# A change to a kernel

A Trainium2 kernel in raw Bass. Each change is traced through the code before it is run; then its result is given, and at the end why.

## The inputs

From the reference program:

~~~python
D_MODEL = 1024
BATCH = 1
SEQ = 256
DEPTH = 1
CHUNK = 64
Q_BLOCK = 128
ATT_HEADS = 8
ATT_HEAD_DIM = 64
ATT_WIDTH = ATT_HEADS * ATT_HEAD_DIM
IDX_HEADS = 8
IDX_DIM = 64
TOPK_MAX = 256
REL_BUCKETS = 32
REL_MAX_DIST = 1024
CONV_CH = 512
CONV_WIDTH = 31
N_BRANCH = 2
PEER_HEADS = 8
N_KEYS = 128
N_EXPERTS = N_KEYS * N_KEYS
PEER_QDIM = 256
PEER_HALF = PEER_QDIM // 2
PEER_TOPK = 16
PEER_TOKEN_BLOCK = 128
PLE_DIM = 256
EPS = 1e-6
IN_WIDTHS = (ATT_WIDTH, ATT_WIDTH, ATT_WIDTH, IDX_HEADS * IDX_DIM, IDX_DIM, IDX_HEADS, 2 * CONV_CH, N_BRANCH * D_MODEL)
IN_TOTAL = 3 * ATT_WIDTH + IDX_HEADS * IDX_DIM + IDX_DIM + IDX_HEADS + 2 * CONV_CH + N_BRANCH * D_MODEL
CTX_LEN = 256
GRID_W = 64
D_MIX = D_MODEL
D_CONV = D_MIX // 2
D_RWKV = D_MIX - D_CONV
RWKV_HEAD = 64
RWKV_HEADS = D_RWKV // RWKV_HEAD
W_LORA = 64
A_LORA = 64
G_LORA = 128
N_DIR = 2
D_FF = ((8 * D_MODEL // 3 + 127) // 128) * 128
PROJ = 3 * D_CONV + 3 * D_RWKV + W_LORA + A_LORA + G_LORA
def setup_inputs(seed=0):
    out = dict(first_inputs(seed))
    for name, value in second_inputs(seed + 1).items():
        if name != "x":
            out[name + "_2"] = value
    return out
def setup_inputs(seed=0):
    import zlib
    import numpy as np
    out = dict(_drawn_inputs(seed))
    spreads = {}
    factors = {'rel_bias': 3.026,
     'b_gate': 5.868,
     'q_norm_g': 3.935,
     'k_norm_g': 4.287,
     'conv_ln_b': 3.869,
     'ple_norm_g': 6.212,
     'ctx_2': 8.0,
     'c_ctx_2': 8.0,
     'ada_b_2': 4.541,
     'rw_w0_2': 3.631,
     'rw_w_up_2': 8.0,
     'rw_a0_2': 2.868,
     'rw_k_k_2': 24.172,
     'rw_k_a_2': 8.0,
     'rw_ln_g_2': 5.931,
     'rw_ln_b_2': 64.0,
     'ffn_conv_b_2': 40.77,
     'norm2_g_2': 3.113}
    for name, (base, spread) in spreads.items():
        noise = np.random.default_rng([zlib.crc32(name.encode()), seed]).standard_normal(out[name].shape)
        drawn = base * np.exp(spread * noise) if base else spread * noise
        out[name] = __import__('jax').numpy.asarray(drawn.astype(out[name].dtype))
    for name, factor in factors.items():
        out[name] = (out[name] * factor).astype(out[name].dtype)
    return out
~~~

## The kernel

This version passes the check below. Parts that the changes do not touch are left out, as marked.

~~~python
from contextlib import ExitStack
import math
import numpy as np
import concourse.bass as bass
from concourse import mybir
F32 = mybir.dt.float32
U32 = mybir.dt.uint32
ALU = mybir.AluOpType
ACT = mybir.ActivationFunctionType
AX_X = mybir.AxisListType.X
P = 128
T = 256
TB = T // P
D = 1024
DC = D // P
AH = 8
HD = 64
AW = AH * HD
CONV_CH, TAPS = 512, 31
# ... lines 20 to 22 left out
REL_BUCKETS, REL_MAX = 32, 1024
# ... lines 24 to 27 left out
DFF = ((8 * D // 3 + 127) // 128) * 128
FC = DFF // P
GW = 64
GR = T // GW
CH = 64
NCH = T // CH
RC = 512 // P
DECAY_SCALE = math.exp(-0.5)
EPS, GN_EPS = 1e-6, 64e-5
HIDE = -1e30
# ... lines 38 to 51 stand in the diff
        at += n
# ... lines 53 to 56 left out
    at, out = 0, {}
# ... lines 58 to 62 left out
    cols, n = const_columns()
    out = np.zeros((P, n), np.float32)
    def put(name, a):
        at, w = cols[name]
        out[:, at:at + w] = a
# ... lines 68 to 90 left out
    half = REL_BUCKETS // 2
# ... lines 92 to 98 left out
def weight_tiles(dram):
    order = []
    def tile(name, *parts, width=512):
        order.append((name, width, parts))
    def part(w, k0, kc, c0, n, at=0):
        return (w[k0 * P:(k0 + kc) * P, c0:c0 + n].rearrange("(k p) n -> p k n", p=P), kc, at, n)
# ... lines 105 to 114 left out
    for i in range(2):
        tile(f"att_out{i}", part(dram["w_att_out"], 0, CC, 512 * i, 512))
    for i in range(2):
# ... lines 118 to 125 stand in the diff
    tile("ctx_lora", part(w, 0, DC, LORA0, 128), width=128)
# ... lines 127 to 142 left out
def build(nc, dram, out_dram):
# ... lines 144 to 146 left out
    tile_at = {name: i for i, (name, _, _) in enumerate(tiles)}
    with ExitStack() as ctx:
        sems = {}
        def S(name):
            if name not in sems:
                sems[name] = ctx.enter_context(nc.semaphore(name))
            return sems[name]
        def whole(handle, shape):
            return handle[tuple(slice(0, n) for n in shape)]
        def sb(name, shape, dt=F32):
            return whole(ctx.enter_context(nc.sbuf_tensor(name, shape, dt)), shape)
        class Steps:
            def __init__(self, eng, name):
                self.eng, self.sem, self.n = eng, S(name), 0
            def run(self, ins):
                ins.then_inc(self.sem, 1)
                self.n += 1
            def settle(self, behind=0):
                if self.n > behind:
                    self.eng.wait_ge(self.sem, self.n - behind)
            def link(self, ins):
                self.run(ins)
                self.settle()
        const = sb("const", [P, n_const])
        small = sb("small", [P, n_small])
        ring = sb("weights", [P, WSLOTS, 4096])
        xres = sb("xres", [P, TB, D])
# ... lines 174 to 179 stand in the diff
            return const[0:p, at:at + n]
        def C(name, i=0, n=1):
            at = SC[name][0] + i
            return small[:, at:at + n]
        G = [whole(ctx.enter_context(nc.psum_tensor(f"gemm{i}", [P, 1024], F32)), [P, 1024]) for i in range(2)]
# ... lines 185 to 188 left out
            def take(self, n, dt=F32):
                a = arena[:, self.at:self.at + n]
                self.at += n
                assert self.at <= ARENA, self.at
                return a if dt == F32 else a.bitcast(dt)
# ... lines 194 to 204 left out
        mixT = chunks(DC)
        toep = r.take(AH * T).rearrange("p (s t) -> p s t", s=AH)
        toepf = r.take(AH * T)
# ... lines 208 to 223 left out
        biasm = r.take(AH * T)
# ... lines 225 to 231 stand in the diff
        dots = r.take(8).rearrange("p (g n) -> p g n", g=2)
        gelu = r.take(8).rearrange("p (g n) -> p g n", g=2)
        acts = r.take(8).rearrange("p (g n) -> p g n", g=2)
# ... lines 235 to 251 stand in the diff
        gbc = r.take(D)
        r = rest
# ... lines 254 to 270 left out
        a2 = actT.rearrange("p c t -> p (c t)")
# ... lines 272 to 275 left out
            def tile(flat=None):
                a = r.take(1024) if flat is None else flat
                return a.rearrange("p (c t) -> p c t", c=RC)
# ... lines 279 to 309 left out
            def take(self, n, dt=F32):
                if self.at < after_rows < self.at + n:
                    self.at = hold
                return Region.take(self, n, dt)
# ... lines 314 to 317 left out
        gup = r.take(512)
# ... lines 319 to 325 left out
        fgbc = r.take(D)
        assert r.at <= after_rows
        r = Region(after_mod)
# ... lines 329 to 335 stand in the diff
        x_back = Scan()
        x_back.full, x_back.tiles, x_back.wide, x_back.group = x_m.full, x_m.tiles, x_m.wide, x_m.group
        x_back.k, x_back.kk, x_back.v, x_back.vtok, x_back.r = x_m.k, x_m.kk, x_m.v, x_m.vtok, x_m.r
        x_back.lora, x_back.pc, x_back.MT, x_back.N = x_m.lora, x_m.pc, x_m.MT, x_m.N
        x_back.Q, x_back.yT = x_m.Q, x_m.yT
        slot = [ring[:, tile_at[name] % WSLOTS, :].rearrange("p (i n) -> p i n", i=4) for name in ("x_cx", "x_cb")]
# ... lines 342 to 349 left out
        ctok = Region(after_mod + 1024).take(TB * D).rearrange("p (b n) -> p b n", b=TB)
        cnormed = ctx_m.N.rearrange("p d q c n -> p (d q c n)").rearrange("p (b n) -> p b n", b=TB)
        def bc(ap, *shape):
            while len(ap.shape) < len(shape):
                ap = ap.unsqueeze(len(ap.shape))
            return ap.to_broadcast(list(shape))
        n_parts = [0, 0]
        landed_at = []
        for i, (_, _, parts) in enumerate(tiles):
# ... lines 359 to 368 left out
                    sp.wait_ge(S("tile_done"), i - WSLOTS + 1)
# ... lines 370 to 374 left out
        def pe_tile(pe, name, buffer=True):
            i = tile_at[name]
            _, width, parts = tiles[i]
            pe.wait_ge(S(f"landed{i % WSLOTS}"), landed_at[i])
            if buffer and i >= 2:
                pe.wait_ge(S(f"freed{i % 2}"), i // 2)
            kc = parts[0][1]
            return ring[:, i % WSLOTS, 0:kc * width].rearrange("p (k n) -> p k n", n=width), G[i % 2]
# ... lines 383 to 389 left out
            mm.then_inc(S("tile_done"), 1)
# ... lines 391 to 397 left out
            mm.then_inc(S("tile_done"), 1)
        def product(eng, name, chunks=4):
            i = tile_at[name]
            eng.wait_ge(S("tile_done"), i + 1)
            return G[i % 2]
        def freed(name):
            return S(f"freed{tile_at[name] % 2}")
        def feat(ps, n=4):
# ... lines 406 to 411 stand in the diff
        def act_norm(act, tag, src, dst, col, ready=(), gain=False):
            blocks = TB if tag == "n6" else 1
            for b in range(blocks):
                for name, v in ready:
                    act.wait_ge(S(name), v if blocks == 1 else b + 1)
                nc.scalar.activation(dst[:, b, :], src[:, b, :], ACT.Square,
                                     accum_out=stat[:, col + b:col + b + 1]).then_inc(S("norm_squares"), 1)
            act.wait_ge(S("norm_squares"), so_far(tag, TB, TB))
            nc.scalar.activation(stat[:, col + 2:col + 4], stat[:, col:col + 2], ACT.Sqrt, scale=1.0 / D,
                                 bias=K("eps")).then_inc(S("norm_root"), 1)
            if not gain:
                act.wait_ge(S("norm_recip"), so_far(tag, 1, 1))
                nc.scalar.activation(dst[:, 0, :], src[:, 0, :], ACT.Copy,
                                     scale=stat[:, col + 4:col + 5]).then_inc(S("normed_ok"), 1)
        def dve_norm(dve, steps, tag, src, dst, col, gain=None, ready=()):
            if tag != "n6":
                for name, v in ready:
                    dve.wait_ge(S(name), v)
                nc.vector.tensor_tensor_reduce(dst[:, 1, :], src[:, 1, :], src[:, 1, :], 1.0, 0.0, ALU.mult, ALU.add,
                                               stat[:, col + 1:col + 2]).then_inc(S("norm_squares"), 1)
            dve.wait_ge(S("norm_root"), so_far(tag, 1, 1))
            nc.vector.reciprocal(stat[:, col + 4:col + 6], stat[:, col + 2:col + 4]).then_inc(S("norm_recip"), 1)
            dve.wait_ge(S("norm_recip"), so_far(tag, 1, 1))
            for b in range(TB) if gain is not None else (1,):
                r_ = stat[:, col + 4 + b:col + 5 + b]
                if gain is None:
                    ins = nc.vector.tensor_scalar(dst[:, b, :], src[:, b, :], r_, None, ALU.mult)
                else:
                    ins = nc.vector.scalar_tensor_tensor(dst[:, b, :], src[:, b, :], r_, gain, ALU.mult, ALU.mult)
                ins.then_inc(S("normed_ok"), 1)
        def pe_turn(pe, tag, src, banks, ready=()):
# ... lines 443 to 479 left out
        def pe_project(pe):
# ... lines 481 to 495 left out
            for b in range(TB):
                for k in range(DC):
                    mm = nc.tensor.matmul(out[:, 512 + b * AH:512 + (b + 1) * AH], actT[:, k, b * P:(b + 1) * P],
# ... lines 499 to 505 stand in the diff
            mm.then_inc(S("toep_pe"), 1)
# ... lines 507 to 526 left out
                mm = nc.tensor.matmul(AUX[:, 0, 0:T], K("conv_mean"), ycv[:, c, :], start=(c == 0), stop=(c == CC - 1))
# ... lines 528 to 531 left out
                mm = nc.tensor.matmul(AUX[:, 1, 0:T], K("conv_mean"), ysq[:, c, :], start=(c == 0), stop=(c == CC - 1))
# ... lines 533 to 574 left out
        def act_first(act):
            act.wait_ge(S("const_in"), 16)
            act_norm(act, "n1", xres, normed, 0, ready=[("x_in", 16)])
            act.wait_ge(S("small_in"), 16)
# ... lines 579 to 584 stand in the diff
                nc.scalar.copy(qk[:, 2 * g:2 * g + 2, :], toks(product(act, name))).then_inc(freed(name), 1)
            act.wait_ge(freed("k"), tile_at["k"] // 2 + 1)
            act.wait_ge(freed("q"), tile_at["q"] // 2 + 1)
# ... lines 588 to 635 left out
        def dve_first(dve, st):
            st.run(nc.vector.memset(upad[:, :, 0:TAPS - 1], 0.0))
            dve_norm(dve, st, "n1", xres, normed, 0, ready=[("x_in", 16)])
# ... lines 639 to 644 stand in the diff
            dve.wait_ge(freed("glu_a"), tile_at["glu_a"] // 2 + 1)
            st.settle()
            for j in range(TAPS):
                for c in range(CC):
                    w = C("conv_w", c * TAPS + j)
                    src = upad[:, c, j:j + T]
# ... lines 651 to 655 left out
            st.settle()
            dve.sem_inc(S("conv_y"), 1)
# ... lines 658 to 663 stand in the diff
            nc.vector.tensor_tensor(qk4, qk4, bc(qks, P, 4 * AH, HD), ALU.mult).then_inc(S("qk_n"), 1)
# ... lines 665 to 667 left out
            for b in range(TB):
# ... lines 669 to 684 left out
                for i in range(TOPK // 8):
                    src = score[:, 0:n] if i == 0 else work[:, b, 0:n]
# ... lines 687 to 689 left out
                st.link(nc.vector.tensor_scalar(work[:, b, 0:n], work[:, b, 0:n], TAKEN / 3, HIDE,
                                                ALU.is_gt, ALU.mult))
# ... lines 692 to 697 stand in the diff
            for b in range(TB):
# ... lines 699 to 704 stand in the diff
                                                work[:, b, 0:n].unsqueeze(1).to_broadcast([P, AH, n]), ALU.add))
# ... lines 706 to 712 left out
                st.link(nc.vector.tensor_reduce(ssum, logit[:, :, 0:n], AX_X, ALU.add))
# ... lines 714 to 736 stand in the diff
        def wait_freed(eng, name):
            eng.wait_ge(freed(name), tile_at[name] // 2 + 1)
        CONST_HEAD = KC["flip"][0]
        def sp_start(sp):
            sp.dma_start(xres, dram["x"].rearrange("(b p) d -> p b d", p=P)).then_inc(S("x_in"), 16)
            sp.dma_start(const[:, 0:CONST_HEAD], dram["const"][:, 0:CONST_HEAD]).then_inc(S("const_in"), 16)
            sp.dma_start(small[:, :], dram["small"]).then_inc(S("small_in"), 16)
        def pool_first(pool):
# ... lines 745 to 756 stand in the diff
        GROUPS = 2 * TURNS + 1
# ... lines 758 to 765 left out
        def turn_slots(b, t, first=0, count=RING):
            for k in range(first, first + count):
                n = NSEL * b + k
# ... lines 769 to 774 stand in the diff
            pe_turn(pe, "n2", normed, aux)
            turned(pe, "n2")
            pe.wait_ge(S("keys_in"), 16)
            for i in range(QUARTERS + 1):
                if i < QUARTERS:
                    pe_features(pe, f"peer_q{i}", actT)
                if i:
                    wait_freed(pe, f"peer_q{i - 1}")
                    for b in range(TB):
                        if i > 2:
                            pe.wait_ge(S("sc_cp"), TB * (i - 3) + b + 1)
                        for g in range(4 * i - 4, 4 * i):
                            mm = nc.tensor.matmul(AUX[:, score_bank(i - 1, b), (g % 4) * P:(g % 4 + 1) * P],
                                                  qpT[:, g, b * P:(b + 1) * P], keysT[:, g, :], start=True, stop=True)
# ... lines 789 to 795 stand in the diff
                    nc.scalar.copy(qpT[:, 4 * i:4 * i + 4, :], feat(product(act, f"peer_q{i}"))).then_inc(
# ... lines 797 to 809 left out
            yield
# ... lines 811 to 824 stand in the diff
                nc.vector.tensor_copy(actT[:, 2 * i:2 * i + 2, :],
# ... lines 826 to 990 left out
        def dve_ple(dve, st):
            dve_norm(dve, st, "n3", xres, normed, 16, ready=[("sums_read", TB)])
            copy_turned(dve, "n3", aux, lambda c: C("ple_g", c), None, actT, 1)
            for i in range(2):
                cols = slice(512 * i, 512 * (i + 1))
# ... lines 996 to 999 left out
        def pe_ple(pe):
            pe_turn(pe, "n3", normed, aux, ready=[("sums_read", TB)])
            turned(pe, "n3")
            for i in range(2):
# ... lines 1004 to 1010 stand in the diff
                    freed(f"ple_proj{i}"), 1)
            yield
# ... lines 1013 to 1131 stand in the diff
                e += [f"X{n}"] + ([f"ST{n}"] if n < SOLVE_LEVELS - 1 else []) + ([f"S{n}"] if n < SOLVE_LEVELS - 2 else [])
# ... lines 1133 to 1200 left out
        def wait_solves(pe, m, pair):
            for g in range(2):
                for who in ("dve", "act"):
# ... lines 1204 to 1210 stand in the diff
            elif m.apart:
# ... lines 1212 to 1327 left out
        def pe_pair(pe, m, t, d, j):
# ... lines 1329 to 1359 left out
            for n in range(SOLVE_LEVELS):
                for g in range(2):
                    bk = banks_of(full, g)
                    AT, A, _, X = m.group[g][:4]
# ... lines 1364 to 1404 left out
        def act_pair(act, m, t, d, j):
            full, pair = m.full, 2 * d + j
            sv_ = Solve(act, full)
            for g in range(2):
                X = m.group[g][3]
# ... lines 1410 to 1417 left out
            for g in range(2):
                X = m.group[g][3]
# ... lines 1420 to 1440 left out
        def dve_pair(dve, st, m, t, d, j):
# ... lines 1442 to 1462 left out
            for n in range(SOLVE_LEVELS):
                for g in range(2):
                    X = m.group[g][3]
# ... lines 1466 to 1529 left out
        def pe_ctx_in(pe):
# ... lines 1531 to 1536 stand in the diff
                for c in range(n_chunks):
                    for k in range(DC):
                        mm = nc.tensor.matmul(out[:, c * T:(c + 1) * T], w[:, k, c * P:(c + 1) * P], actT[:, k, :],
                                              start=(k == 0), stop=(k == DC - 1))
                        if c == n_chunks - 1 and k == DC - 1:
                            mm.then_inc(S("tile_done"), 1)
                        n += 1
                        if n % 12 == 0:
# ... lines 1545 to 1551 stand in the diff
            yield
            yield
            nc.scalar.copy(ctx_m.k, feat(product(act, "ctx_k"))).then_inc(freed("ctx_k"), 1)
# ... lines 1555 to 1560 left out
        def act_lora(act, m, t, name):
            ps = product(act, name)
            nc.scalar.activation(m.lora[0:64, 0, :], ps[0:64, 0:T], ACT.Tanh)
            if m.full:
# ... lines 1565 to 1571 stand in the diff
        back = {}
# ... lines 1573 to 1593 left out
        def act_x_in(act):
# ... lines 1595 to 1597 left out
            def take(name, dst):
                nc.scalar.copy(dst, feat(product(act, name))).then_inc(freed(name), 1)
# ... lines 1600 to 1608 left out
            take("x_cc", ucc[:, :, 1:T + 1])
# ... lines 1610 to 1616 stand in the diff
            copy_turned(dve, "n4", aux, gain, shift, actT, 1)
# ... lines 1618 to 1671 left out
            out_steps(pairs[TB * RC:]).then_inc(S("tile_done"), 1)
# ... lines 1673 to 1679 left out
        def pe_chain_x(pe):
            steps = pe_chain(pe, x_m, "x")
            next(steps)
# ... lines 1683 to 1689 stand in the diff
            mm.then_inc(S("rgate_pe"), 1)
# ... lines 1691 to 1694 left out
                st.run(nc.vector.scalar_tensor_tensor(m.x[:, c, :], m.r[:, c, :], C("r_k", c), m.k[:, c, :],
                                                      ALU.mult, ALU.mult))
# ... lines 1697 to 1706 left out
                st.run(nc.vector.tensor_scalar(m.x[:, c, :], m.x[:, c, :], C("ln_b", c), None, ALU.add))
# ... lines 1708 to 1727 left out
                st.run(nc.vector.scalar_tensor_tensor(m.yT[:, c, :], m.yT[:, c, :], C("ln_g", c), m.x[:, c, :],
                                                      ALU.mult, ALU.add))
# ... lines 1730 to 1743 left out
        def pe_ff(pe):
# ... lines 1745 to 1749 left out
            for i in range(n_tiles):
# ... lines 1751 to 1755 left out
                for k, b in whole_tile:
# ... lines 1757 to 1760 left out
                    if f == FC - 1 or i < n_tiles - 1 and (k, b) == whole_tile[-1]:
                        mm.then_inc(S("tile_done"), 1)
        def act_ff(act):
            act_norm(act, "n5", xres, normed, 40, ready=[("rw_out_ok", 2)])
# ... lines 1765 to 1771 stand in the diff
                if i >= 2:
# ... lines 1773 to 1777 left out
                for c in range(2):
                    nc.scalar.activation(fsil[:, at + c, :], facc[:, at + c, :], ACT.Silu,
                                         bias=C("ffn_b", 2 * i + c)).then_inc(S("fsil_ok"), 1)
# ... lines 1781 to 1811 left out
        def dve_end(dve, st):
            last = f"down{(FC + 3) // 4 - 1}"
            for b in range(TB):
                dve.wait_ge(S("tile_done"), tile_at[last] + 1 + b)
# ... lines 1816 to 1822 stand in the diff
        def sp_end(sp):
            for b in range(TB):
                sp.wait_ge(S("normed_ok"), so_far("n6", TB, b + 1))
                sp.dma_start(out_dram[b * P:(b + 1) * P, :], normed[:, b, :]).then_inc(S("out"), 16)
# ... lines 1827 to 1850 left out
        beside = [select_stage(b, q) for b in range(TB) for q in range(QUARTERS) if b or q]
# ... lines 1852 to 1869 stand in the diff
                    pieces[-1].append((i, k))
# ... lines 1871 to 1943 left out
def kernel(**inputs):
# ... lines 1945 to 1947 left out
    def cols(v):
        return np.ascontiguousarray(v).reshape(-1, P).T
    C_, n_small = small_columns()
    small = np.zeros((P, n_small), np.float32)
    def put(name, v):
        at, n = C_[name]
        small[:, at:at + n] = v
# ... lines 1955 to 1969 left out
    for name, key in (("k_k", "rw_k_k_2"), ("k_a", "rw_k_a_2"), ("r_k", "rw_r_k_2"), ("ln_g", "rw_ln_g_2"),
# ... lines 1971 to 1977 stand in the diff
        "small": small,
# ... lines 1979 to 1983 left out
# ... lines 1984 to 1995 stand in the diff
    nc = bacc.Bacc("TRN2", target_bir_lowering=False, num_devices=1)
    dram = {k: nc.dram_tensor("in_" + k, v.shape, F32, kind="ExternalInput").ap() for k, v in arrays.items()}
# ... lines 1998 to 2001 left out
~~~

## The check

Each version is built for the chip and then run in the instruction-level simulator with its race detector on. The run must end, and the outputs must be finite and agree with the reference within bounds. A version can fail by a data race, a semaphore race, a deadlock, NaN or inf, wrong values, a read of memory that it has not written, or a refusal by the build. The simulator fills memory that was never written with NaN and refuses most reads of bytes that still belong to an earlier tile. The race detector takes semaphore waits and drains, with what follows from them, as order. Queue order serves between TensorE's matmuls and transposes, except in the row-tile case below; on another engine it does not order a compute instruction's write after an earlier compute instruction's read, whatever the distance. It also counts as data races, when nothing orders them, two engines on one PSUM bank and 32-partition quadrant, reads included; two matmuls from different row tiles of one tiling mode into one bank and quadrant; and two Pool instructions in which different Q7 cores both read or both write the same 16 partitions, the cores being counted from each operand's start partition. A wait on an engine's compute instruction covers its earlier compute instructions. Most reads of SBUF or PSUM bytes last written under another tensor's name are refused, padding included.

## Change 1, to the kernel above

~~~diff
--- before.py
+++ after.py
@@ -38,14 +38,15 @@
 TAKEN = -3e38
 SOLVE_LEVELS = int(math.log2(CH))
 RING = 6
+ADA_SLOTS = 4
 WSLOTS = 2
-ARENA = 35584
+ARENA = 35488
 Q0, K0, V0, QI0, KI0, WI0, GLU0, GATE0 = 0, 512, 1024, 1536, 2048, 2112, 2120, 3144
 CB0, CC0, CX0, R0, K20, V20, LORA0 = 0, 512, 1024, 1536, 2048, 2560, 3072
 def small_columns():
     widths = dict(attn_g=8, ple_g=8, norm1_g=8, norm2_g=8, q_g=1, k_g=1, conv_b=4, conv_ln_g=4,
                   conv_ln_b=4, b_gate=16, conv_w=4 * TAPS, ada_b=48, short_w=12, w0=8, a0=8, k_k=4,
-                  k_a=4, r_k=4, ln_g=4, ln_b=4, ffn_w=9 * FC, ffn_b=FC, c=16)
+                  k_a=4, r_k=4, ln_g=4, ln_b=4, ffn_w=9 * FC, ffn_b=FC)
     at, out = 0, {}
     for name, n in widths.items():
         out[name] = (at, n)
@@ -118,8 +119,6 @@
         tile(f"mix_out{i}", part(dram["w_out"], 0, DC, 512 * i, 512))
     for i in range(4):
         tile(f"peer_q{i}", part(dram["w_peer_q"], 0, DC, 512 * i, 512))
-    for i in (0, 1, 2, 3, 6, 7, 8, 9, 4, 5, 10, 11):
-        tile(f"ada{i}", part(dram["ada_w"], 0, DC, 512 * i, 512))
     w = dram["w_in_2"]
     tile("ctx_k", part(w, 0, DC, K20, 512))
     tile("ctx_v", part(w, 0, DC, V20, 512))
@@ -174,6 +173,9 @@
         actT = sb("actT", [P, DC, T])
         normed = sb("normed", [P, TB, D])
         stat = sb("stat", [P, 64])
+        modT = sb("mod", [P, 6 * DC, 2])
+        scaleT = sb("mod_scale", [P, 3, DC])
+        onemka = sb("onemka", [P, RC])
         arena = sb("arena", [P, ARENA])
         def K(name, p=P):
             at, n = KC[name]
@@ -225,7 +227,9 @@
         hbias = biasm[0:AH, 0:3 * P]
         onehot = biasm[0:REL_BUCKETS, 3 * P:6 * P]
         relb = biasm[0:REL_BUCKETS, 6 * P:6 * P + AH]
+        adaw = r.take(ADA_SLOTS * D).rearrange("p (i k) -> p i k", i=ADA_SLOTS)
         assert r.at <= ARENA - 3072
+        silu_c = normed
         r = Region()
         eidx = r.take(TB * NSEL, U32).rearrange("p (b n) -> p b n", b=TB)
         gate = r.take(TB * NSEL).rearrange("p (b n) -> p b n", b=TB)
@@ -235,17 +239,12 @@
         diag = r.take(8 * P).rearrange("p (g n) -> p g n", g=8)
         rows = r.take(RING * 2 * D).rearrange("p (g n) -> p g n", g=RING)
         after_rows = r.at
-        modT = r.take(4 * DC * 2).rearrange("p (g n) -> p g n", n=2)
-        scaleT = r.take(3 * DC).rearrange("p (g n) -> p g n", g=3)
         carry = r.take(512)
-        onemka = r.take(RC)
         loraup = r.take(2 * 512).rearrange("p (d n) -> p d n", d=2)
         gatebc = r.take(2 * D).rearrange("p (g n) -> p g n", g=2)
         hold = r.at
-        cpad = r.take(32 * DC).rearrange("p (k n) -> p k n", n=32)
         after_mod = r.at
         qpT = chunks(16)
-        modrow = qpT.rearrange("p c t -> p (c t)")[:, 0:1024]
         rest = r
         r = Region(ARENA - 3072)
         keysT = r.take(2 * PH * NK).rearrange("p (g n) -> p g n", g=2 * PH)
@@ -329,7 +328,6 @@
         pT = r.take(512).rearrange("p (k t) -> p k t", k=2)
         pproj = r.take(2048).rearrange("p (b n) -> p b n", b=TB)
         sgate = Region(after_rows - 3072).take(2048).rearrange("p (b n) -> p b n", b=TB)
-        cbc = a2[:, 0:1024].rearrange("p (k n) -> p k n", k=DC)
         ctx_m.tiles, ctx_m.wide = ("ctx_k", "ctx_lora", "ctx_v"), G
         x_m.tiles = ("x_k", "x_lora", "x_v")
         x_m.wide = [AUX[:, 2 * i:2 * i + 2, :].rearrange("p i n -> p (i n)") for i in range(2)]
@@ -406,6 +404,13 @@
             return ps[:, 0:n * T].rearrange("p (c t) -> p c t", c=n)
         def toks(ps):
             return ps[:, :].rearrange("p (b n) -> p b n", b=TB)
+        ACT_LOADS = ("lora", "ctx", "pT", "gup", "fg")
+        def act_load(act, name, dst, src):
+            if ACT_LOADS.index(name):
+                act.wait_ge(S("act_load"), 16 * ACT_LOADS.index(name))
+            act.dma_start(dst, src).then_inc(S("act_load"), 16)
+        def act_loaded(name):
+            return 16 * (ACT_LOADS.index(name) + 1)
         NORM_ORDER = ("n1", "n2", "nc", "n3", "n4", "n5", "n6")
         def so_far(tag, per_norm, n):
             return NORM_ORDER.index(tag) * per_norm + n
@@ -499,7 +504,7 @@
                                           w[:, k, P:P + AH], start=(k == 0), stop=(k == DC - 1))
             mm.then_inc(S("tile_done"), 1)
         def pe_attention(pe):
-            pe.wait_ge(S("toep_in"), 16)
+            pe.wait_ge(S("rel_in"), 64)
             turned(pe, "n1")
             for i in range(4):
                 mm = nc.tensor.matmul(aux[i], K("flip"), toepf[:, 512 * i:512 * (i + 1)], start=True, stop=True)
@@ -579,6 +584,8 @@
             act.wait_ge(S("rel_pe"), 1)
             nc.scalar.copy(hbias, AUX[0:AH, 0, 0:3 * P]).then_inc(S("rel_cp"), 1)
             copy_turned(act, "n1", aux, lambda c: C("attn_g", c), None, actT, 0)
+            act.wait_ge(S("c_in"), 16)
+            nc.scalar.activation(silu_c, silu_c, ACT.Silu).then_inc(S("silu_c"), 1)
             act.wait_ge(S("const_rest"), 16)
             nc.scalar.activation(sg, feat(product(act, "glu_g")), ACT.Sigmoid).then_inc(freed("glu_g"), 1)
             for g, name in enumerate(("q", "k")):
@@ -639,6 +646,11 @@
             dve.wait_ge(S("small_in"), 16)
             copy_turned(dve, "n1", aux, lambda c: C("attn_g", c), None, actT, 1)
             dve.wait_ge(S("const_rest"), 16)
+            mod = dve_modulation(dve, st)
+            def some(n):
+                for _ in range(n):
+                    next(mod, None)
+            some(6)
             ps = feat(product(dve, "glu_a"))
             dve.wait_ge(freed("glu_g"), tile_at["glu_g"] // 2 + 1)
             nc.vector.tensor_tensor(upad[:, :, TAPS - 1:], ps, sg, ALU.mult).then_inc(freed("glu_a"), 1)
@@ -658,6 +670,7 @@
             dve.wait_ge(S("qk_sq"), 1)
             nc.vector.tensor_reduce(qks, qksq.rearrange("p g (h d) -> p (g h) d", d=HD), AX_X,
                                     ALU.add).then_inc(S("qk_ss"), 1)
+            some(10)
             dve.wait_ge(S("qk_rt"), 1)
             st.link(nc.vector.reciprocal(qks, qks))
             qk4 = qk.rearrange("p g (h d) -> p (g h) d", d=HD)
@@ -692,6 +705,7 @@
             dve.wait_ge(S("cv_mean"), 1)
             st.link(nc.vector.tensor_tensor(ycv, ycv, AUX[:, 0:1, 0:T].to_broadcast([P, CC, T]), ALU.subtract))
             nc.vector.tensor_tensor(ysq, ycv, ycv, ALU.mult).then_inc(S("cv_sq"), 1)
+            some(8)
             dve.wait_ge(S("cv_rt"), 1)
             st.link(nc.vector.reciprocal(lnr, lnr))
             nc.vector.tensor_tensor(ycv, ycv, lnr.unsqueeze(1).to_broadcast([P, CC, T]), ALU.mult).then_inc(S("cv_n"), 1)
@@ -699,6 +713,7 @@
                 n = P * (b + 1)
                 if b:
                     dve.wait_ge(S("pt_pe"), b)
+                    some(2)
                 off = T - n
                 dve.wait_ge(S("toep_cp"), 1)
                 st.link(nc.vector.tensor_tensor(bias8[:, :, 0:n], toep[:, :, off:off + n],
@@ -714,23 +729,31 @@
                 st.link(nc.vector.reciprocal(ssum, ssum))
                 nc.vector.tensor_tensor(logit[:, :, 0:n], logit[:, :, 0:n], bc(ssum, P, AH, n),
                                         ALU.mult).then_inc(S("lg_n"), 1)
+            some(7)
+            st.settle()
             for i in range(2):
+                if i:
+                    some(3)
                 dve.wait_ge(freed("gate2"), tile_at["gate2"] // 2 + 1)
                 dve.wait_ge(freed("gate3"), tile_at["gate3"] // 2 + 1)
                 nc.vector.tensor_tensor(mixT[:, 4 * i:4 * i + 4, :], feat(product(dve, f"conv_out{i}")),
                                         gates[:, DC + 4 * i:DC + 4 * i + 4, :], ALU.mult).then_inc(
                                             freed(f"conv_out{i}"), 1)
             for i in range(2):
+                some(3)
                 nc.vector.tensor_tensor(ysq, feat(product(dve, f"att_out{i}")), gates[:, 4 * i:4 * i + 4, :],
                                         ALU.mult).then_inc(freed(f"att_out{i}"), 1)
                 dve.wait_ge(freed(f"att_out{i}"), tile_at[f"att_out{i}"] // 2 + 1)
                 nc.vector.tensor_tensor(mixT[:, 4 * i:4 * i + 4, :], mixT[:, 4 * i:4 * i + 4, :], ysq,
                                         ALU.add).then_inc(S("mix_ok"), 2)
                 dve.wait_ge(S("mix_ok"), 2 * i + 2)
-            add_product(dve, "mix_out", "x1")
+            some(10)
+            add_product(dve, "mix_out", "x1", between=lambda: some(6 * DC + 2 * DC))
         bias8 = biasm.rearrange("p (s t) -> p s t", s=AH)
-        def add_product(dve, name, tag):
+        def add_product(dve, name, tag, between=None):
             for i in range(2):
+                if i and between:
+                    between()
                 dst = xres[:, :, 512 * i:512 * (i + 1)]
                 nc.vector.tensor_tensor(dst, toks(product(dve, f"{name}{i}")), dst, ALU.add).then_inc(
                     freed(f"{name}{i}"), 1)
@@ -745,12 +768,35 @@
             pool.dma_start(relb, dram["rel_bias"]).then_inc(S("rel_in"), 16)
             pool.dma_start(onehot, dram["onehot"]).then_inc(S("rel_in"), 16)
             pool.wait_ge(S("rel_cp"), 1)
-            pool.dma_start(scratch, hbias).then_inc(S("scr"), 16)
-            pool.wait_ge(S("scr"), 16)
+            pool.dma_start(scratch, hbias).then_inc(S("rel_in"), 16)
+            pool.wait_ge(S("rel_in"), 48)
             overlap = bass.AP(scratch.tensor, 0, [[1, P], [3 * P, AH], [1, T]])
-            pool.dma_start(toepf.rearrange("p (s t) -> p s t", s=AH), overlap).then_inc(S("toep_in"), 16)
+            pool.dma_start(toepf.rearrange("p (s t) -> p s t", s=AH), overlap).then_inc(S("rel_in"), 16)
             pool.dma_start(keysT, dram["keysT"]).then_inc(S("keys_in"), 16)
             pool.dma_start(gbc, dram["ffn_norm_g"].partition_broadcast(P)).then_inc(S("gbc_in"), 16)
+            pool.wait_ge(S("turn_pe"), so_far("n1", DC // 2, DC // 2))
+            pool.dma_start(silu_c.rearrange("p n k -> p (n k)"), dram["cc"].partition_broadcast(P)).then_inc(S("c_in"), 16)
+            for j in range(6 * DC):
+                if j >= ADA_SLOTS:
+                    pool.wait_ge(S("ada_used"), j - ADA_SLOTS + 1)
+                pool.dma_start(adaw[:, j % ADA_SLOTS, :], dram["ada_wT"][j * P:(j + 1) * P, :]).then_inc(
+                    S(f"ada_in{j % ADA_SLOTS}"), 16)
+        def dve_modulation(dve, st):
+            dve.wait_ge(S("silu_c"), 1)
+            for j in range(6 * DC):
+                slot = j % ADA_SLOTS
+                dve.wait_ge(S(f"ada_in{slot}"), 16 * (j // ADA_SLOTS + 1))
+                both = j < 2 * DC
+                for n in range(2 if both else 1):
+                    rest = (1.0, 0.0, ALU.mult, ALU.add, modT[:, j, n:n + 1])
+                    w, c = adaw[:, slot, :], silu_c[:, n, :]
+                    if n == both:
+                        nc.vector.tensor_tensor_reduce(w, w, c, *rest).then_inc(S("ada_used"), 1)
+                    else:
+                        product_ = mixT[:, 4 * (j % 2):4 * (j % 2) + 4, :].rearrange("p c t -> p (c t)")
+                        st.settle(1)
+                        st.run(nc.vector.tensor_tensor_reduce(product_, w, c, *rest))
+                    yield
         scratch = nc.dram_tensor("bias_rows", (AH, 3 * P), F32, kind="Internal").ap()
         GROUP = RING // 2
         TURNS, REST = divmod(NSEL, RING)
@@ -769,6 +815,7 @@
                 yield k, n % RING, t * RING + n, t + n // RING + 1
         QUARTERS = 4
         SELECT_PIECES = 5
+        SELECT_TURNS = 20
         def score_bank(quarter, b):
             return 2 * (quarter % 2) + b
         def pe_queries(pe):
@@ -789,7 +836,7 @@
                         mm.then_inc(S("sc_pe"), 1)
         def act_queries(act):
             wait_freed(act, "mix_out0")
-            act_norm(act, "n2", xres, normed, 8, ready=[("dve_mixed", 1)], gain=True)
+            act_norm(act, "n2", xres, normed, 8, ready=[("dve_mixed", 1), ("ada_used", 6 * DC)], gain=True)
             copy_turned(act, "n2", aux, None, None, actT, 0)
             for i in range(QUARTERS + 1):
                 if i < QUARTERS:
@@ -811,14 +858,26 @@
         def dve_queries(dve, st):
             wait_freed(dve, "mix_out0")
             wait_freed(dve, "mix_out1")
-            st.link(nc.vector.memset(cpad, 0.0))
-            dve.sem_inc(S("cpad_zero"), 1)
-            wait_freed(dve, "mix_out0")
-            wait_freed(dve, "mix_out1")
             dve.sem_inc(S("dve_mixed"), 1)
             dve.wait_ge(S("gbc_in"), 16)
             dve_norm(dve, st, "n2", xres, normed, 8, gain=gbc)
             copy_turned_plain(dve, "n2")
+            for part, n in ((slice(0, 2 * DC), 2), (slice(2 * DC, 6 * DC), 1)):
+                dst = modT[:, part, 0:n]
+                bias = C("ada_b", part.start, part.stop - part.start)
+                st.run(nc.vector.tensor_tensor(dst, dst, bc(bias, P, part.stop - part.start, n), ALU.add))
+            st.settle()
+            for g, first, n, gain in NORMS.values():
+                ins = nc.vector.scalar_tensor_tensor(scaleT[:, g, :], modT[:, first + DC:first + 2 * DC, n], 1.0,
+                                                     C(gain, 0, DC), ALU.add, ALU.mult)
+            ins.then_inc(S("mod_ok"), 1)
+            st.run(nc.vector.tensor_scalar(onemka, C("k_a", 0, RC), -1.0, 1.0, ALU.mult, ALU.add))
+            for g, first in enumerate((2 * DC, 5 * DC)):
+                diag8 = gatebc[:, g, :].rearrange("p (c n) -> p c n", c=DC)
+                ins = nc.vector.tensor_tensor(diag8, K("ident").unsqueeze(1).to_broadcast([P, DC, P]),
+                                              modT[:, first:first + DC, 0:1].to_broadcast([P, DC, P]), ALU.mult)
+                ins.then_inc(S("gdiag_ok"), 1)
+            st.settle()
         def copy_turned_plain(dve, tag):
             for i in (1, 3):
                 dve.wait_ge(S("turn_pe"), so_far(tag, DC // 2, i + 1))
@@ -1004,7 +1063,7 @@
                 pe_tokens(pe, f"ple_gate{i}", actT)
         def act_ple_proj(act):
             act.wait_ge(S("cdone"), 1)
-            act.dma_start(pT, dram["pT"].rearrange("(k p) t -> p k t", p=P)).then_inc(S("pT_in"), 16)
+            act_load(act, "pT", pT, dram["pT"].rearrange("(k p) t -> p k t", p=P))
             yield
             for i in range(2):
                 nc.scalar.copy(pproj[:, :, 512 * i:512 * (i + 1)], toks(product(act, f"ple_proj{i}"))).then_inc(
@@ -1013,119 +1072,38 @@
         def pe_ple_proj(pe):
             yield
             pe.wait_ge(S("cdone"), 1)
-            pe.wait_ge(S("pT_in"), 16)
+            pe.wait_ge(S("act_load"), act_loaded("pT"))
             for i in range(2):
                 pe_tokens(pe, f"ple_proj{i}", pT)
             yield
-        FEAT_TILES = (0, 1, 2, 3, 6, 7, 8, 9)
-        GATE_TILES = (4, 5, 10, 11)
-        MOD_STEP = 6
-        MOD_PIECES = 1 + len(FEAT_TILES) * DC // MOD_STEP
-        GATE_PIECES = 2 + len(GATE_TILES) * DC // MOD_STEP
-        NORMS = dict(x1=(0, 0, 0, "norm1_g"), ctx=(1, 0, 1, "norm1_g"), x2=(2, 2 * DC, 0, "norm2_g"))
+        NORMS = dict(x1=(0, 0, 0, "norm1_g"), ctx=(1, 0, 1, "norm1_g"), x2=(2, 3 * DC, 0, "norm2_g"))
         def act_modulation(act):
             wait_freed(act, "mix_out1")
-            act.dma_start(loraup, dram["lora_up"].rearrange("d p n -> p d n")).then_inc(S("lora_in"), 16)
-            act.wait_ge(S("cpad_zero"), 1)
-            nc.scalar.activation(cpad[:, :, 0:2], C("c", 0, 2 * DC).rearrange("p (n k) -> p k n", n=2),
-                                 ACT.Silu).then_inc(S("silu_c"), 1)
-        def pe_modulation(pe):
-            pe.wait_ge(S("silu_c"), 1)
-            wait_freed(pe, "peer_q2")
-            wait_freed(pe, "peer_q3")
-            n = 0
-            for at, i in enumerate(FEAT_TILES):
-                w, _ = pe_tile(pe, f"ada{i}", buffer=False)
-                h, s_ = divmod(at, 4)
-                for k in range(DC):
-                    mm = nc.tensor.matmul(G[0][32 * s_:32 * s_ + 32, 512 * h:512 * h + 512], cpad[:, k, :], w[:, k, :],
-                                          start=(k == 0), stop=(k == DC - 1), tile_position=(0, 32 * s_))
-                    if k == DC - 1:
-                        mm.then_inc(S("tile_done"), 1)
-                    n += 1
-                    if n % MOD_STEP == 0:
-                        yield
-            yield
-        def act_mod_turn(act):
-            act.wait_ge(S("tile_done"), tile_at["ada9"] + 1)
-            nc.scalar.copy(modrow, G[0]).then_inc(S("modrow_ok"), 1)
-            yield
-            act.wait_ge(S("modt_pe"), 1)
-            for h in range(2):
-                cols = G[1][:, 512 * h:512 * h + 512].rearrange("p (c s n) -> p c s n", c=4, s=4)[:, :, :, 0:2]
-                nc.scalar.copy(modT[:, 16 * h:16 * h + 16, :].rearrange("p (s c) n -> p c s n", s=4),
-                               cols).then_inc(S("modt_ok"), 1)
-            act.wait_ge(S("modt_ok"), 2)
-            for slot in range(2):
-                act.sem_inc(S(f"freed{slot}"), len(FEAT_TILES) // 2)
-            yield
-        def pe_mod_turn(pe):
-            yield
-            pe.wait_ge(S("modrow_ok"), 1)
-            for h in range(2):
-                for c in range(4):
-                    mm = nc.tensor.transpose(G[1][:, 512 * h + c * P:512 * h + (c + 1) * P],
-                                             modrow[:, 512 * h + c * P:512 * h + (c + 1) * P], K("ident"))
-            mm.then_inc(S("modt_pe"), 1)
-            yield
-        def dve_mod_turn(dve, st):
-            yield
-            dve.wait_ge(S("modt_ok"), 2)
-            for half in range(2):
-                dst = modT[:, 16 * half:16 * half + 16, :]
-                st.run(nc.vector.tensor_tensor(dst, dst, bc(C("ada_b", 24 * half, 16), P, 16, 2), ALU.add))
-            st.settle()
-            for g, first, n, gain in NORMS.values():
-                ins = nc.vector.scalar_tensor_tensor(scaleT[:, g, :], modT[:, first + DC:first + 2 * DC, n], 1.0,
-                                                     C(gain, 0, DC), ALU.add, ALU.mult)
-            ins.then_inc(S("mod_ok"), 1)
-            st.link(nc.vector.tensor_scalar(onemka, C("k_a", 0, RC), -1.0, 1.0, ALU.mult, ALU.add))
-            dve.wait_ge(S("mod_ok"), 1)
-            yield
+            act_load(act, "lora", loraup, dram["lora_up"].rearrange("d p n -> p d n"))
         def act_ctx_load(act):
             act.wait_ge(S("sc_pe"), QUARTERS * TB)
-            act.dma_start(ctok, dram["ctx"].rearrange("(b p) d -> p b d", p=P)).then_inc(S("ctx_in"), 16)
+            act_load(act, "ctx", ctok, dram["ctx"].rearrange("(b p) d -> p b d", p=P))
         def act_ctx_norm(act):
             act.wait_ge(S("gates_done"), QUARTERS * TB)
-            act_norm(act, "nc", ctok, cnormed, 24, ready=[("ctx_in", 16)])
+            act_norm(act, "nc", ctok, cnormed, 24, ready=[("act_load", act_loaded("ctx"))])
         def dve_ctx_norm(dve, st):
-            dve_norm(dve, st, "nc", ctok, cnormed, 24, ready=[("ctx_in", 16)])
+            dve_norm(dve, st, "nc", ctok, cnormed, 24, ready=[("act_load", act_loaded("ctx"))])
         def modulated(norm):
             g, first, n, _ = NORMS[norm]
             return (lambda c: scaleT[:, g, c:c + 1]), (lambda c: modT[:, first + c, n:n + 1])
-        def act_gate_in(act):
-            for g, at in enumerate((2 * D, 5 * D)):
-                act.dma_start(gatebc[:, g, :], dram["ada_b"][at:at + D].partition_broadcast(P)).then_inc(
-                    S("gatebc_in"), 16)
-            yield
         def pe_gates(pe):
-            yield
-            pe.wait_ge(S("cbc_ok"), 1)
-            n = 0
-            for i in GATE_TILES:
-                w, out = pe_tile(pe, f"ada{i}")
-                for k in range(DC):
-                    mm = nc.tensor.matmul(out[:, 0:512], cbc[:, k, :], w[:, k, :], start=(k == 0), stop=(k == DC - 1))
-                    if k == DC - 1:
-                        mm.then_inc(S("tile_done"), 1)
-                    n += 1
-                    if n % MOD_STEP == 0:
-                        yield
-            yield
-        def dve_gates(dve, st):
-            dve.wait_ge(S("tile_done"), tile_at["peer_q3"] + 1)
-            dve.wait_ge(S("silu_c"), 1)
-            nc.vector.tensor_copy(cbc, cpad[:, :, 0:1].to_broadcast([P, DC, P])).then_inc(S("cbc_ok"), 1)
-            yield
-            dve.wait_ge(S("gatebc_in"), 32)
-            for piece in range(GATE_PIECES - 1):
-                for at, i in enumerate(GATE_TILES):
-                    if (DC * (at + 1) - 1) // MOD_STEP != piece:
-                        continue
-                    dst = gatebc[:, at // 2, 512 * (at % 2):512 * (at % 2 + 1)]
-                    nc.vector.tensor_tensor(dst, dst, product(dve, f"ada{i}")[:, 0:512], ALU.add).then_inc(
-                        freed(f"ada{i}"), 1)
-                yield
+            pe.wait_ge(S("gdiag_ok"), 2)
+            wait_freed(pe, "peer_q2")
+            wait_freed(pe, "peer_q3")
+            for g in range(2):
+                for h in range(2):
+                    mm = nc.tensor.matmul(G[g][:, 512 * h:512 * (h + 1)], K("conv_mean"),
+                                          gatebc[:, g, 512 * h:512 * (h + 1)], start=True, stop=True)
+                mm.then_inc(S("gates_pe"), 1)
+        def act_gates(act):
+            for g in range(2):
+                act.wait_ge(S("gates_pe"), g + 1)
+                nc.scalar.activation(gatebc[:, g, :], G[g], ACT.Copy, scale=float(CONV_CH)).then_inc(S("gatebc_ok"), 1)
         def pe_events(full):
             e = ["B", "AT", "A"] + (["G"] if full else []) + ["BV"] + (["H"] if full else [])
             for n in range(SOLVE_LEVELS):
@@ -1204,7 +1182,7 @@
                     sv_ = Solve(pe, m.full)
                     sv_.wait(who, g, pair, sv_.events[who][-1])
         def pe_direction(pe, m, t, d):
-            pe.wait_ge(S("lora_in"), 16)
+            pe.wait_ge(S("act_load"), act_loaded("lora"))
             if d == 0:
                 pe.wait_ge(S(t + "vt_cp"), 1)
                 pe.wait_ge(S(t + "kk_max"), 1)
@@ -1531,6 +1509,7 @@
             pe_turn(pe, "nc", cnormed, [aux[2], aux[3]], ready=[("mod_ok", 1)])
             yield
             turned(pe, "nc")
+            pe.wait_ge(S("gatebc_ok"), 2)
             n = 0
             for name, n_chunks in (("ctx_k", 4), ("ctx_v", 4), ("ctx_lora", 1)):
                 w, out = pe_tile(pe, name)
@@ -1545,7 +1524,7 @@
                             yield
         def act_ctx_in(act):
             act.wait_ge(S("mod_ok"), 1)
-            act.wait_ge(S("tile_done"), tile_at["ada11"] + 1)
+            act.wait_ge(S("tile_done"), tile_at["peer_q3"] + 1)
             gain, shift = modulated("ctx")
             copy_turned(act, "nc", [aux[2], aux[3]], gain, shift, actT, 0)
             yield
@@ -1565,7 +1544,7 @@
                 nc.scalar.activation(m.lora[:, 1, :], ps[:, T:2 * T], ACT.Sigmoid)
             nc.scalar.copy(m.lora[64:P, 0, :], ps[64:P, 0:T]).then_inc(freed(name), 1)
         def dve_ctx_in(dve, st):
-            dve.wait_ge(S("tile_done"), tile_at["ada11"] + 1)
+            dve.wait_ge(S("tile_done"), tile_at["peer_q3"] + 1)
             gain, shift = modulated("ctx")
             copy_turned(dve, "nc", [aux[2], aux[3]], gain, shift, actT, 1)
             yield
@@ -1610,7 +1589,7 @@
             all_of(direction)
             next(back["act"])
             take("x_cb", cb)
-            act.dma_start(gup, dram["g_up"]).then_inc(S("gup_in"), 16)
+            act_load(act, "gup", gup, dram["g_up"])
         def dve_x_in(dve, st):
             dve_norm(dve, st, "n4", xres, normed, 32, ready=[("ple_ok", 2)])
             gain, shift = modulated("x1")
@@ -1683,7 +1662,7 @@
             pe.wait_ge(S("rk_ok"), 1)
             head_means([aux[0], aux[1]], x_m.x, "bonus_pe")
             next(steps)
-            pe.wait_ge(S("gup_in"), 16)
+            pe.wait_ge(S("act_load"), act_loaded("gup"))
             for c in range(RC):
                 mm = nc.tensor.matmul(AUX[:, 2 + c // 2, (c % 2) * T:(c % 2 + 1) * T], gup[:, c * P:(c + 1) * P],
                                       x_m.lora[:, 1, :], start=True, stop=True)
@@ -1765,7 +1744,7 @@
             gain, shift = modulated("x2")
             copy_turned(act, "n5", aux, gain, shift, actT, 0)
             act.wait_ge(S("img_zero"), 1)
-            act.dma_start(fgbc, dram["final_g"].partition_broadcast(P)).then_inc(S("fg_in"), 16)
+            act_load(act, "fg", fgbc, dram["final_g"].partition_broadcast(P))
             for i in range(FC // 2):
                 ps = product(act, f"up{i}")
                 at = 2 * (i % 2)
@@ -1816,7 +1795,7 @@
                 st.link(nc.vector.tensor_tensor(normed[:, b, :], AUX[:, 2 * b:2 * b + 2, :].rearrange("p i n -> p (i n)"),
                                                gatebc[:, 1, :], ALU.mult))
                 nc.vector.tensor_tensor(xres[:, b, :], xres[:, b, :], normed[:, b, :], ALU.add).then_inc(S("x5_ok"), 1)
-            dve.wait_ge(S("fg_in"), 16)
+            dve.wait_ge(S("act_load"), act_loaded("fg"))
             dve_norm(dve, st, "n6", xres, normed, 48, gain=fgbc)
         def act_end(act):
             act_norm(act, "n6", xres, normed, 48, ready=[("x5_ok", TB)], gain=True)
@@ -1852,18 +1831,16 @@
         at_select = [[(i, k)] if k != 2 else [(i, 2), (i, 3)]
                      for i, f in enumerate(beside) for k in range(f["pieces"]) if k != 3]
         n_first = len(beside)
-        beside += [dict(pe=pe_modulation, pieces=MOD_PIECES),
-                   dict(pe=pe_mod_turn, act=act_mod_turn, dve=dve_mod_turn, pieces=2),
-                   dict(pe=pe_gates, act=act_gate_in, dve=dve_gates, pieces=GATE_PIECES)]
-        at_gates = [[(i, k)] for i, f in enumerate(beside) for k in range(f["pieces"]) if i >= n_first]
-        n_first = len(beside)
+        beside += [dict(pe=pe_gates, act=act_gates, pieces=1)]
         beside += [dict(act=act_ctx_norm, dve=dve_ctx_norm, pieces=1),
                    dict(pe=pe_ctx_in, act=act_ctx_in, dve=dve_ctx_in, pieces=7)]
         beside += list(scan_stages(ctx_m, "c"))
         beside += [dict(pe=pe_ple_proj, act=act_ple_proj, pieces=2, joined=(0,))]
-        pieces = [list(p) for p in at_gates]
+        pieces = [[] for _ in range(SELECT_TURNS)]
         for n, p in enumerate(at_select):
-            pieces[n * len(at_gates) // len(at_select)] += p
+            pieces[n * SELECT_TURNS // len(at_select)] += p
+        pieces[0].append((n_first, 0))
+        n_first += 1
         for i, f in enumerate(beside[n_first:], n_first):
             for k in range(f["pieces"]):
                 if k in f.get("joined", ()):
@@ -1971,7 +1948,6 @@
                       ("ln_b", "rw_ln_b_2"), ("ffn_b", "ffn_conv_b_2")):
         put(name, cols(a[key][0].reshape(-1)))
     put("ffn_w", a["ffn_conv_w_2"][0].reshape(9, FC, P).transpose(2, 1, 0).reshape(P, -1))
-    put("c", np.concatenate([cols(a["c_2"][0]), cols(a["c_ctx_2"])], axis=1))
     heads = [2 * (s % 4) + s // 4 for s in range(AH)]
     arrays = {
         "x": a["x"][0],
@@ -1984,12 +1960,12 @@
         "experts": np.concatenate([a["peer_u"][0], a["peer_v"][0]], axis=1),
         "pT": np.ascontiguousarray(a["p"][0, 0].T),
         "ctx": a["ctx_2"][0],
+        "cc": np.concatenate([a["c_2"][0], a["c_ctx_2"]]),
         "lora_up": np.concatenate([a["rw_w_up_2"][0], a["rw_a_up_2"][0]], axis=1),
         "g_up": a["rw_g_up_2"][0],
-        "ada_b": a["ada_b_2"][0],
         "final_g": a["final_g_2"],
         "w_in": a["w_in"][0], "w_conv_out": a["w_conv_out"][0], "w_att_out": a["w_att_out"][0],
-        "w_out": a["w_out"][0], "w_peer_q": a["w_peer_q"][0], "ada_w": a["ada_w_2"][0],
+        "w_out": a["w_out"][0], "w_peer_q": a["w_peer_q"][0], "ada_wT": np.ascontiguousarray(a["ada_w_2"][0].T),
         "w_in_2": a["w_in_2"][0], "w_ple_gate": a["w_ple_gate"][0], "w_ple_proj": a["w_ple_proj"][0],
         "w_out_2": a["w_out_2"][0], "ffn_w_up": a["ffn_w_up_2"][0], "ffn_w_down": a["ffn_w_down_2"][0],
     }
~~~

### Trace

1. Hunks in order.
- Constants: ADA_SLOTS = 4, ARENA 35584 to 35488, `c` column dropped.
- The twelve `ada` weight tiles go.
- `modT`, `scaleT` and `onemka` become own SBUF tensors.
- `adaw` (4 x 1024 floats) enters the first arena phase, and `silu_c = normed`.
- The arena copies, `cpad`, `modrow` and `cbc` go.
- `act_load` chains five ACT DMAs on one semaphore.
- `rel_in` replaces `scr` and `toep_in`, with counts 48 and 64.
- ACT applies Silu to `silu_c`. DVE interleaves `dve_modulation` through `some(n)`.
- Pool loads `cc` and 48 blocks of 128 rows of `ada_wT`.
- `dve_queries` adds biases and builds `scaleT`, `onemka` and the gate diagonals.
- `pe_gates` and `act_gates` broadcast gates through G.
- NORMS x2 moves to 3*DC; schedule and host arrays follow.

2. Tile numbering. Twelve tiles go, so later indices fall by 12, and both `i % 2` and `i % WSLOTS` are kept. Does `ctx_k` get a free G? `pe_tile` waits `freed >= i//2`, now met by the peer_q tiles. `pe_gates` uses G in between, but `pe_ctx_in` adds `wait_ge(S("gatebc_ok"), 2)`, and `pe_gates` waits for peer_q2 and peer_q3 to be freed. Closed.

3. Space. New tensors take 96 + 24 + 4 = 124 floats; the arena gives back 96 and `small` 16. Net growth is 12 floats, 48 bytes before padding. The const width is in left-out lines, so the total cannot be formed. The `assert r.at <= ARENA - 3072` after `adaw` also depends on left-out takes. Nothing printed shows an overflow.

4. `act_load`. Can one wait be met by different increments? Lora ends at 16; ctx waits 16 and ends at 32; pT waits 32, gup 48, fg 64. Only one DMA is in flight, so each multiple has one meaning. The queue order lora, ctx, pT, gup, fg fits the stages, with pT after `cdone`. Closed.

5. `rel_in`. relb and onehot give 32. Pool waits `rel_cp`, then the scratch DMA gives 48, Pool waits 48, and the overlap read gives 64. PE waits 64 before reading `toepf`. The earlier PE wait before `rel_pe` is left out. The scratch write is complete before the DRAM read, as the Trainium skill's DMA page requires of a dependent DMA. Closed on the printed lines.

6. `silu_c`. It aliases `normed`, which PE reads in the n1 turn. Pool waits `turn_pe` 4, all four turns, before loading `cc`. ACT waits `c_in` 16 and applies Silu in place. DVE waits `silu_c` 1. ACT's n2 norm waits `ada_used` 48 before writing `normed`. DVE's n2 write follows waits on mix_out0 and mix_out1, freed by later DVE instructions, so its reads are covered. Closed.

7. `dve_modulation` trips. j = 0..15 have two steps each (32), j = 16..47 one each (32), total 64. Calls: 6 + 10 + 8 + 2 + 7 = 33 before mixT is first written for the gates, so all 16 `product_` writes are issued, and `st.settle()` covers them. `some(64)` between the two mix_out halves exhausts the rest. Each `product_` is 4 x 256 = 1024 elements, matching `w` and `c`. Closed.

8. Slots. j = 4 needs `ada_used` 1, j = 47 needs 44. Each slot has its own `ada_in` semaphore, and DVE waits 16 at j = 0, 48 at j = 8, 192 at j = 47. Is one load per slot in flight? Pool waits for that slot's consumer first, so yes. Closed against Pool.

9. The two steps of one j on DVE. For j = 0, `both` is True. n = 0: `st.settle(1)` emits nothing when st.n is at most 1, otherwise waits for all but the last st step; then `st.run(...tensor_tensor_reduce(product_, w, c, *rest))` reads `w`, slot 0. n = 1: `n == both`, so `tensor_tensor_reduce(w, w, c, *rest)` writes that same `w`. What orders this write after the n = 0 read? The n = 1 branch has no settle. The slot wait stands before the n loop. `yield` emits nothing, and within `some(6)` the next step follows immediately. The n = 0 increment on the st semaphore is not waited on before the n = 1 write: the next j's `settle(1)` comes later, and even that leaves the newest step out.

10. Does DVE queue order suffice? The check states that outside TensorE, queue order does not order a write after an earlier read, whatever the distance. The Trainium skill's VectorE page says the DRAIN is a start-to-start gap and not a data-visibility fence; its measurements are of read-after-write, so the check's own rule decides here. The surrounding code guards such a pair: `dve.wait_ge(S("mix_ok"), 2 * i + 2)` stands after the read of `ysq` and before its rewrite. The write to `w` therefore lacks an order after the read, over 4096 bytes per partition, for j = 0 to 15 on every schedule.

11. Bias and scales. The TTR results in `modT` are covered by the mix_out1 wait. Bias adds are settled before `scaleT`. x2 uses shift 3*DC and scale 4*DC; gates use 2*DC and 5*DC, the natural order of 48 columns. ctx uses n = 1, filled for j < 16. Closed.

12. Gate broadcast. The diagonal times `conv_mean`, presumed 1/512 from its use as a mean over 512 channels, scaled by 512 gives the gate on every partition. ACT overwrites `gatebc[:, g]` after `gates_pe` g + 1, which covers both matmuls reading it. PE waits `gdiag_ok` 2. Closed, with the constant's fill left out.

13. Progress. Pool waits for the n1 turns, ACT for `cc`, DVE for Silu, and Pool's reloads for DVE. No printed wait points back into this chain.

14. Forecast: the first `some(6)` should expose an unordered DVE write of `adaw` after the preceding DVE read of the same slot. It is certain in the printed instruction order and comes early in the run; the unformed space sum is only a possibility. A data race is expected.

Verdict before the run: it fails with a data race (chance of passing: 10 in 100).

### Result

The version passed the check. It also gave the right result on a Trainium2 chip.

## Why change 1 passed

A near version failed with a data race:

~~~text
RaceCondition: Single-core race (core 0)
WRITE(arena) without proper synchronization with prior op WRITE(arena) which is DVE instruction #10, but this WRITE is only synchronized with DVE instructions through #5.
Prior Instruction I-6178 : DVE TENSOR_TENSOR_REDUCE wait:S[ada_in0]>=16 out=[dt.float32@arena_set+26048:[[35488, 128], [1, 1024]], dt.float32@mod_set:[[96, 128], [1, 1]]] in=[dt.float32@arena_set+28096:[[35488, 128], [1, 1024]], dt.float32@normed_set:[[2048, 128], [1, 1024]], 0, 1] isa_opcode=174 verify=True op_name=TENSOR_TENSOR_REDUCE rd1_en=True subdim=0 shape=CustomDveShape.TTSS imm2=0.0 row=1 perf_max=0 stateful=False 
[cut]
~~~

From that version to this one:

~~~diff
--- before.py
+++ after.py
@@ -647,5 +647,5 @@
             copy_turned(dve, "n1", aux, lambda c: C("attn_g", c), None, actT, 1)
             dve.wait_ge(S("const_rest"), 16)
-            mod = dve_modulation(dve)
+            mod = dve_modulation(dve, st)
             def some(n):
                 for _ in range(n):
@@ -731,4 +731,5 @@
                                         ALU.mult).then_inc(S("lg_n"), 1)
             some(7)
+            st.settle()
             for i in range(2):
                 if i:
@@ -781,7 +782,6 @@
                 pool.dma_start(adaw[:, j % ADA_SLOTS, :], dram["ada_wT"][j * P:(j + 1) * P, :]).then_inc(
                     S(f"ada_in{j % ADA_SLOTS}"), 16)
-        def dve_modulation(dve):
+        def dve_modulation(dve, st):
             dve.wait_ge(S("silu_c"), 1)
-            dve.wait_ge(S("rel_in"), 48)
             for j in range(6 * DC):
                 slot = j % ADA_SLOTS
@@ -789,8 +789,12 @@
                 both = j < 2 * DC
                 for n in range(2 if both else 1):
-                    ins = nc.vector.tensor_tensor_reduce(biasm[:, 0:D], adaw[:, slot, :], silu_c[:, n, :], 1.0, 0.0,
-                                                         ALU.mult, ALU.add, modT[:, j, n:n + 1])
+                    rest = (1.0, 0.0, ALU.mult, ALU.add, modT[:, j, n:n + 1])
+                    w, c = adaw[:, slot, :], silu_c[:, n, :]
                     if n == both:
-                        ins.then_inc(S("ada_used"), 1)
+                        nc.vector.tensor_tensor_reduce(w, w, c, *rest).then_inc(S("ada_used"), 1)
+                    else:
+                        product_ = mixT[:, 4 * (j % 2):4 * (j % 2) + 4, :].rearrange("p c t -> p (c t)")
+                        st.settle(1)
+                        st.run(nc.vector.tensor_tensor_reduce(product_, w, c, *rest))
                     yield
         scratch = nc.dram_tensor("bias_rows", (AH, 3 * P), F32, kind="Internal").ap()
~~~

The riskiest part is the full-size product that each `tensor_tensor_reduce` must write although only the sum in `modT` is wanted.

In the near version all products went to `biasm[:, 0:D]`. Its message names two unordered WRITEs on the arena. The prior one is I-6178, DVE #10: it waits `ada_in0`>=16 and reads normed from offset 0, so it is j = 0, n = 0. The message does not name the later write; j = 0, n = 1 is likely, since it had the same output and no wait.

Here the n = 1 product and every product for j >= 16 overwrite `w`, a weight row loaded for that j, which Pool refills only after `ada_used`. The n = 0 products alternate between two halves of `mixT`. Before j = 2 reuses j = 0's half, `st.settle(1)` leaves at most the newest st step open, j = 1's or a later one. `st.settle()` after `some(7)` comes at step 33, past the last n = 0 product (step 31), and covers them before the gates write `mixT`.

The deciding rule, from the check and the message, is that two DVE writes to the same bytes need a wait or an explicit drain between them. The in-place write of `w` after n = 0 read it has no wait, yet passed; the detector's reason is not shown.

The trace in hindsight. The forecast was wrong. Step 9 located a real gap in waits: n = 0 reads `w`, then `tensor_tensor_reduce(w, w, c, *rest)` writes it. Step 10 turned the check's sentence on queue order into a certain race. That sentence, read literally, disagrees with the result, so this step could not be refuted from it alone.

What step 10 left untested is that the writer also reads exactly the same bytes, in the same element order, on the same engine. The Trainium skill's TensorE page calls VectorE's queue strict FIFO. Its VectorE page says that the next op waits for the pipe to empty, but that one which is not held starts earlier, and here both instructions start in the same quadrants, so the wait for an empty pipe cannot be relied on. The stale results on that page are all read-after-write. That supports the chip result; that the in-place read is also what satisfies the detector is only likely.

Step 7 closed the `mixT` products with the final settle alone. It never traced the write-after-write between j and j + 2, which `st.settle(1)` orders and which is the kind of hazard the near run exposes. Its counts of 33 and 64 are right.

To carry over. When an instruction has a throwaway output, trace every reuse of that output as a write after a write, and find the wait for each. Treat an in-place rewrite of an operand that the previous instruction on the same engine only read as a separate case, less certain than a write over a write.
